# A change to a kernel

A Trainium2 kernel in Tile for eight cores. Each change is traced through the code before it is run; then its result is given, and at the end why.

## The inputs

From the reference program:

~~~python
D_MODEL = 1024
BATCH = 1
SEQ = 512
DEPTH = 1
CHUNK = 64
N_MEM = 256
EPS = 1e-6
NEG_INF = -1e30
N_NORMS = 6
BRANCH_DIM = D_MODEL // 2
N_BRANCH = 3
HEAD_DIM = 64
A_Q_HEADS = BRANCH_DIM // HEAD_DIM
A_KV_HEADS = 2
A_GROUP = A_Q_HEADS // A_KV_HEADS
A_Q_DIM = A_Q_HEADS * HEAD_DIM
A_KV_DIM = A_KV_HEADS * HEAD_DIM
WINDOW = 128
WINDOW_CHUNKS = WINDOW // CHUNK
ATT_BLOCK = 128
SGU_CHUNK = 128
SGU_GROUPS = 4
SGU_DIM = BRANCH_DIM
SGU_GROUP_DIM = SGU_DIM // SGU_GROUPS
POOL_WINDOWS = (2, 4, 8, 16)
POOL_GROUPS = 4
POOL_DIM = BRANCH_DIM
POOL_GROUP_DIM = POOL_DIM // POOL_GROUPS
IN_SIZES = (A_Q_DIM, A_KV_DIM, A_KV_DIM, SGU_DIM, SGU_DIM, POOL_DIM, N_BRANCH * D_MODEL)
IN_DIM = A_Q_DIM + 2 * A_KV_DIM + 2 * SGU_DIM + POOL_DIM + N_BRANCH * D_MODEL
MEM_HEADS = 4
MEM_HEAD_DIM = 128
MEM_DIM = MEM_HEADS * MEM_HEAD_DIM
D_FF = 4 * D_MODEL
kernel_name = "hybrid_gated_parallel_streaming_trunk"
_drawn_inputs = setup_float32
def setup_float32(seed: int = 0) -> dict:
    key = jax.random.key(0)
    ks = jax.random.split(key, 20)
    f32 = jnp.float32
    def dense(k, shape, fan_in):
        return jax.random.normal(k, shape, f32) * (fan_in ** -0.5)
    return {
        "x": jax.random.normal(ks[0], (BATCH, SEQ, D_MODEL), f32),
        "mem": jax.random.normal(ks[1], (BATCH, N_MEM, D_MODEL), f32),
        "g_norm": 1.0 + 0.1 * jax.random.normal(ks[2], (DEPTH, N_NORMS, D_MODEL), f32),
        "g_mem": 1.0 + 0.1 * jax.random.normal(ks[3], (DEPTH, D_MODEL), f32),
        "w_in": dense(ks[4], (DEPTH, D_MODEL, IN_DIM), D_MODEL),
        "attn_sinks": 0.5 * jax.random.normal(ks[5], (DEPTH, A_Q_HEADS), f32),
        "w_spatial": dense(ks[6], (DEPTH, SGU_GROUPS, SGU_CHUNK, SGU_CHUNK), SGU_CHUNK),
        "b_spatial": 1.0 + 0.1 * jax.random.normal(ks[7], (DEPTH, SGU_GROUPS, SGU_CHUNK), f32),
        "g_sgu": 1.0 + 0.1 * jax.random.normal(ks[8], (DEPTH, SGU_DIM), f32),
        "w_pool": dense(ks[9], (DEPTH, POOL_GROUPS, POOL_GROUP_DIM, POOL_GROUP_DIM), POOL_GROUP_DIM),
        "pool_scale": 1.0 + 0.1 * jax.random.normal(ks[10], (DEPTH, POOL_DIM), f32),
        "w_branch": dense(ks[11], (DEPTH, N_BRANCH, BRANCH_DIM, D_MODEL), BRANCH_DIM),
        "w_out": dense(ks[12], (DEPTH, D_MODEL, D_MODEL), D_MODEL),
        "w_q_mem": dense(ks[13], (DEPTH, D_MODEL, MEM_DIM), D_MODEL),
        "w_kv_mem": dense(ks[14], (DEPTH, D_MODEL, 2 * MEM_DIM), D_MODEL),
        "w_o_mem": dense(ks[15], (DEPTH, MEM_DIM, D_MODEL), MEM_DIM),
        "w_up": dense(ks[16], (DEPTH, D_MODEL, D_FF), D_MODEL),
        "w_down": dense(ks[17], (DEPTH, D_FF, D_MODEL), D_FF),
    }
def setup_float32(seed=0):
    import zlib
    import numpy as np
    out = dict(_drawn_inputs(seed))
    spreads = {}
    factors = {'attn_sinks': 23.983}
    for name, (base, spread) in spreads.items():
        noise = np.random.default_rng([zlib.crc32(name.encode()), seed]).standard_normal(out[name].shape)
        drawn = base * np.exp(spread * noise) if base else spread * noise
        out[name] = __import__('jax').numpy.asarray(drawn.astype(out[name].dtype))
    for name, factor in factors.items():
        out[name] = (out[name] * factor).astype(out[name].dtype)
    return out
def setup_inputs():
    return {k: jnp.asarray(v).astype(jnp.bfloat16) for k, v in setup_float32(0).items()}
~~~

## The kernel

This version passes the check below. Parts that the changes do not touch are left out, as marked.

~~~python
import concourse.bass as bass
from concourse import mybir
A8 = ("core_a", "core_b", "hbm")
A4 = ("core_a", "core_b")
BF = mybir.dt.bfloat16
F32R = mybir.dt.float32r
F32 = mybir.dt.float32
ACT = mybir.ActivationFunctionType
OP = mybir.AluOpType
AX = mybir.AxisListType
ENG = mybir.EngineType
G = [list(range(8))]
EPS = 1e-6
NEG = -1e30
def input_shard_spec():
    return {
        "attn_sinks": (None, A8),
        "w_spatial": (None, A4, None, None),
        "b_spatial": (None, A4, None),
        "g_sgu": (None, A8),
        "w_branch": (None, None, None, A8),
        "w_out": (None, A8, None),
        "w_kv_mem": (None, None, A8),
        "w_up": (None, None, A8),
        "w_down": (None, A8, None),
    }
def kernel(tc, ins, outs):
    nc = tc.nc
    with tc.sbuf_pool(name="sb", bufs=1) as sb, tc.sbuf_pool(name="wk", bufs=2) as wk, \
            tc.psum_pool(name="ps", bufs=5) as ps, tc.psum_pool(name="pt", bufs=2) as pt, \
            tc.psum_pool(name="pw", bufs=1) as pwp:
        xch = dict(
            sstA=sb.tile([128, 8, 4], F32, name="sstA", tag="sstA"),
            ycA=sb.tile([128, 8, 256], BF, name="ycA", tag="ycA"),
# ... lines 35 to 43 stand in the diff
        names = list(xch) + ["oA0b", "oA1b"]
        with tc.collective(replica_groups=G, shared_outs=[t[:] for t in xch.values()], sems=len(names)) as cc:
            def exch(nm, src, dst=None, **kw):
                dst, sem = xch[nm][:] if dst is None else dst, cc.sems[names.index(nm)]
                inc = cc.remote_dma_broadcast_einops(dst, src, remote_sem=sem, **kw)
                cc.wait_inc(sem, inc, acquire=[dst])
            with tc.manual_schedule(engines={ENG.PE, ENG.Activation, ENG.DVE, ENG.Pool, ENG.SP}):
                body(tc, nc, ins, ins["x"][0], outs[0], sb, wk, ps, pt, pwp, xch, exch)
AG = "R p f -> S p R f"
def body(tc, nc, ins, x, out, sb, wk, ps, pt, pwp, xch, exch):
    te, ve, se, ge, sp = nc.tensor, nc.vector, nc.scalar, nc.gpsimd, nc.sync
    def T(shape, dt, name, tag=None):
        return sb.tile(shape, dt, name=name, tag=tag or name)
    def W(shape, dt, name, tag, bufs=None):
        return wk.tile(shape, dt, name=name, tag=tag, **({"bufs": bufs} if bufs else {}))
    def P(name, dt=F32, cols=512):
        return ps.tile([128, cols], dt, name=name, tag="mm")
    def PT(name, dt=BF, cols=1024):
        return pt.tile([128, cols], dt, name=name, tag="tr")
    def after(dma, inst):
        tc.add_manual_dep(dma.ins, inst.ins.name,
                          mybir.DependencyInfo(mybir.DependencyClass.Sync, mybir.DependencyReason.DATA), reason="pace")
        return dma
    xt = T([128, 4, 1024], BF, "xt", "b1")
    gv_in = T([128, 128], BF, "gv_in")
    se.dma_start(out=gv_in[0:48, :], in_=ins["g_norm"][0].rearrange("j (k p) -> (j k) p", p=128))
    for i in range(4):
        sp.dma_start(out=xt[:, i, :], in_=x[i * 128:(i + 1) * 128, :])
    psc_in = T([4, 128], BF, "psc_in")
    se.dma_start(out=psc_in[:], in_=ins["pool_scale"][0].rearrange("(g p) -> g p", p=128))
    gmem = T([128, 8], BF, "gmem")
    pid = sp.partition_id()
    kvh = pid // 4
    win_v = ins["w_in"][0].rearrange("(k p) c -> p k c", p=128)
    wsv = T([128, 8, 64], BF, "wsv")
    wqk = T([128, 8, 128], BF, "wqk")
    wvc = T([128, 8, 128], BF, "wvc")
    wsu = T([128, 8, 64], BF, "wsu")
    wg = T([128, 8, 384], BF, "wg", "b3")
    def load_in(dst, col, n=64):
        return sp.dma_start(out=dst, in_=win_v[:, :, bass.ds(col, n)])
    load_in(wsv[:], pid * 64 + 1280)
    load_in(wqk[:, :, 0:64], pid * 64)
    load_in(wqk[:, :, 64:128], kvh * 64 + 512)
    load_in(wsu[:], pid * 64 + 768)
    load_in(wvc[:, :, 0:64], kvh * 64 + 640)
    load_in(wvc[:, :, 64:128], pid * 64 + 1792)
    for n in (0, 2):
        load_in(wg[:, :, n * 128:(n + 1) * 128], pid * 128 + (2304 + 1024 * n), 128)
    wpl = T([128, 4, 128], BF, "wpl")
    sp.dma_start(out=wpl[:], in_=ins["w_pool"][0].rearrange("g c d -> c g d"))
    wb = ins["w_branch"][0]
    wb2 = T([128, 4, 128], BF, "wb2")
    sp.dma_start(out=wb2[:], in_=wb[2].rearrange("(g c) d -> c g d", c=128))
    se.preload_act_table_set("exp_and_others")
    ident_f = T([128, 128], F32, "ident_f")
    ge.memset(ident_f[:], 0.0)
    ge.affine_select(out=ident_f[:], in_=ident_f[:], compare_op=OP.not_equal, fill=1.0, base=0,
                     pattern=[[-1, 128]], channel_multiplier=1)
    dts = T([128, 128], F32, "dts")
    ge.iota(dts[:], pattern=[[1, 128]], base=0, channel_multiplier=-1, allow_small_or_imprecise_dtypes=True)
    tp1 = T([128, 128], F32, "tp1")
    ge.iota(tp1[:], pattern=[[1, 128]], base=1, channel_multiplier=0, allow_small_or_imprecise_dtypes=True)
    sink = T([128, 1], BF, "sink")
    ge.dma_start(out=sink[:], in_=ins["attn_sinks"][0].partition_broadcast(128))
    mask = T([128, 2, 256], BF, "mask")
    ge.memset(mask[:], 0.0)
    ge.memset(mask[0:64, :, 192:256], NEG)
    ge.memset(mask[64:128, 1, 0:64], NEG)
    ge.memset(mask[:, 0, 0:128], NEG)
    gsgu = T([128, 64], BF, "gsgu")
    ge.dma_start(out=gsgu[:], in_=ins["g_sgu"][0].partition_broadcast(128))
    wsp = T([128, 128], BF, "wsp")
    ge.dma_start(out=wsp[:], in_=ins["w_spatial"][0, 0])
    bsp = T([1, 128], BF, "bsp")
    ge.dma_start(out=bsp[:], in_=ins["b_spatial"][0])
    ge.dma_start(out=gmem[:], in_=ins["g_mem"][0].rearrange("(p k) -> p k", k=8))
# ... lines 121 to 123 left out
    def warm(n, cols=512):
        for _ in range(n):
            te.matmul(pwm[0][:, 0:cols], wz[:, 0:128], wz[:, 0:cols], start=True, stop=True)
    warm(5)
    ones_f = T([128, 128], F32, "ones_f")
    ve.memset(ones_f[:], 1.0)
    nhalf = T([128, 4], F32, "nhalf")
    ve.memset(nhalf[:], -0.5)
    epst = T([128, 1], F32, "epst")
    ve.memset(epst[:], EPS)
# ... lines 134 to 140 left out
    ident = T([128, 128], BF, "ident")
    ve.tensor_copy(ident[:], ident_f[:])
    gcol = T([128, 52], F32, "gcol")
    rtp = T([128, 128], F32, "rtp")
    ve.reciprocal(rtp[:], tp1[:])
    ones_r = T([128, 128], F32R, "ones_r")
    ve.tensor_copy(ones_r[:], ones_f[:])
    pairm = T([128, 128], F32, "pairm")
    ve.tensor_copy(pairm[:, 0:64], ident_f[:, 64:128])
    ve.tensor_add(pairm[:, 0:64], pairm[:, 0:64], ident_f[:, 0:64])
    ve.tensor_copy(pairm[:, 64:128], pairm[:, 0:64])
    def gc(j):
        return gcol[:, j * 8:j * 8 + 8]
# ... lines 154 to 158 left out
    def sq(i):
        junk = W([128, 1024], BF, f"jx{i}", "junk")
        se.activation(junk[:], xt[:, i, :], ACT.Square, scale=1.0 / 32, accum_out=msx[:, i:i + 1])
    def xT(i):
        tp = PT(f"tpx{i}")
        for k in range(8):
            te.transpose(tp[:, k * 128:(k + 1) * 128], xt[:, i, k * 128:(k + 1) * 128], ident[:])
        return tp
    def xT3():
        tp, tpb = PT("tpx3"), P("tpx3b", BF, 1024)
        for k in (5, 6, 7, 0, 1, 2, 3, 4):
            te.transpose((tp if k < 5 else tpb)[:, k * 128:(k + 1) * 128], xt[:, 3, k * 128:(k + 1) * 128], ident[:])
        return tp, tpb
    def xev(i, tp, lo, hi):
        ve.tensor_tensor(out=hT[:, lo:hi, i * 128:(i + 1) * 128],
                         in0=tp[:, lo * 128:hi * 128].rearrange("p (k t) -> p k t", k=hi - lo),
                         in1=gc(0)[:, lo:hi].unsqueeze(2).broadcast_to([128, hi - lo, 128]), op=OP.mult)
    def row_factor(i):
        s2 = slice(i, i + 2)
        ge.tensor_scalar(out=msx[:, s2], in0=msx[:, s2], scalar1=EPS, scalar2=None, op0=OP.add)
        ge.tensor_tensor(out=rs[:, s2], in0=msx[:, s2], in1=nhalf[:, s2], op=OP.pow)
    def diag(eng, i):
        eng.tensor_scalar(out=dg[:, i, :], in0=ident_f[:], scalar1=rs[:, i:i + 1], scalar2=None, op0=OP.mult)
    def rsrow(i):
        te.matmul(prs[i // 2][:, 0:256], ones_r[:], dg[:, i:i + 2, :].rearrange("p i t -> p (i t)"), start=True, stop=True)
# ... lines 184 to 186 left out
    for i in range(4):
        if i == 0:
            tpg = PT("tpg")
            te.transpose(tpg[:, 0:48], gv_in[0:48, :], ident[0:48, 0:48])
            ve.tensor_copy(gcol[:, 0:48], tpg[:, 0:48])
        tp = xT(i) if i < 3 else xT3()
        sq(i)
        if i < 3:
            xev(i, tp, 0, 8)
        else:
            xev(i, tp[0], 0, 5)
            for k in range(5, 8):
                se.activation(hT[:, k, 384:512], tp[1][:, k * 128:(k + 1) * 128], ACT.Copy, scale=gcol[:, k:k + 1])
        if i == 1:
            row_factor(0)
            diag(ge, 0)
            diag(ge, 1)
# ... lines 204 to 210 left out
    ge.tensor_copy(wsel[:], wtab[:, bass.ds(ge.partition_id() // 2, 1), :])
    ge.tensor_scalar(out=tri[:], in0=dts[:], scalar1=0.0, scalar2=None, op0=OP.is_ge)
    tmpd = T([128, 128], F32, "tmpd")
    ge.tensor_scalar(out=tmpd[:], in0=dts[:], scalar1=wsel[:, 0:1], scalar2=None, op0=OP.is_lt)
    ge.tensor_mul(tri[:], tri[:], tmpd[:])
    ge.tensor_scalar(out=wm[:], in0=wsel[:, 0:1], scalar1=-128.0, scalar2=None, op0=OP.add)
    ge.tensor_scalar(out=tmpd[:], in0=tri[:], scalar1=wsel[:, 1:2], scalar2=None, op0=OP.mult)
    ge.tensor_sub(bandD[:], tmpd[:], ident_f[:])
    ge.tensor_scalar(out=bandE[:], in0=dts[:], scalar1=wm[:], scalar2=wsel[:, 1:2], op0=OP.is_lt, op1=OP.mult)
    ge.tensor_scalar(out=tmpc[:], in0=rtp[:], scalar1=wsel[:, 1:2], scalar2=None, op0=OP.max)
    ge.tensor_mul(tmpc[:], tmpc[:], tri[:])
    ge.tensor_sub(bandF[:], tmpc[:], ident_f[:])
    psv = P("psv")
    prs = [P(f"prs{h}") for h in range(2)]
    pqk = [P(f"pqk{h}") for h in range(2)]
# ... lines 226 to 247 left out
    se.copy(qT[:, 0:256], pqk[0][0:64, 0:256])
    se.copy(rsB[:, 0:256], prs[0][:, 0:256])
    ve.tensor_scalar(out=rs8[:], in0=rs[:], scalar1=0.125, scalar2=None, op0=OP.mult)
    ve.tensor_mul(kT[:, 0:256], pqk[0][64:128, 0:256], rsB[64:128, 0:256])
    se.copy(qT[:, 256:512], pqk[1][0:64, 0:256])
    se.copy(rsB[:, 256:512], prs[1][:, 0:256])
    ve.tensor_mul(kT[:, 256:512], pqk[1][64:128, 0:256], rsB[64:128, 256:512])
    pss = [P(f"pss{i}") for i in range(2)]
    def scores(n):
        o = pss[n // 2][:, (n % 2) * 256:(n % 2) * 256 + 256]
        te.matmul(o, ident[:], mask[:, 0 if n == 0 else 1, :], start=True, stop=False)
# ... lines 259 to 269 left out
    def sgu_gelu():
        ve.scalar_tensor_tensor(out=sv2[:], in0=sv2[:], scalar=1.0, in1=svv, op0=OP.add, op1=OP.mult)
        se.activation(sv2[:], sv2[:], ACT.Tanh, scale=GC)
    pvc = P("pvc")
# ... lines 274 to 277 left out
    ve.tensor_scalar(out=nsink[:], in0=sink[:], scalar1=-1.0, scalar2=None, op0=OP.mult)
# ... lines 279 to 286 left out
    def softmax_max(i):
        s2 = slice(2 * i, 2 * i + 2)
        ve.tensor_reduce(out=mx[:, s2], in_=pss[i][:].rearrange("p (n k) -> p n k", n=2), axis=AX.X, op=OP.max)
        ve.tensor_mul(mx[:, s2], mx[:, s2], rs8[:, s2])
        ve.tensor_scalar(out=negm[:, s2], in0=mx[:, s2], scalar1=-1.0, scalar2=nsink[:], op0=OP.mult, op1=OP.min)
    def softmax_exp(i):
        s2 = slice(2 * i, 2 * i + 2)
        for n in (2 * i, 2 * i + 1):
            se.activation(pa[:, n, :], pss[i][:, (n % 2) * 256:(n % 2) * 256 + 256], ACT.Exp,
                          scale=rs8[:, n:n + 1], bias=negm[:, n:n + 1], accum_out=sm[:, n:n + 1])
        se.activation(es[:, s2], negm[:, s2], ACT.Exp, bias=sinkf[:])
# ... lines 298 to 305 left out
    tpa = [PT(f"tpa{i}") for i in range(2)]
    pv_ = P("pv")
    ya = T([128, 256], BF, "ya")
    def vc_evac(i):
        ve.tensor_tensor(out=vc[:, i:i + 2, :], in0=pvc[:, i * 128:(i + 2) * 128].rearrange("p (t c) -> p t c", t=2),
                         in1=rs[:, i:i + 2].unsqueeze(2).broadcast_to([128, 2, 128]), op=OP.mult)
    def softmax_scale(i):
        s2 = slice(2 * i, 2 * i + 2)
        ve.tensor_add(sm[:, s2], sm[:, s2], es[:, s2])
        ve.reciprocal(rden[:, s2], sm[:, s2])
        for n in (2 * i, 2 * i + 1):
            ve.tensor_scalar(out=pa[:, n, :], in0=pa[:, n, :], scalar1=rden[:, n:n + 1], scalar2=None, op0=OP.mult)
    def paT_mm(i):
        for n in (2 * i, 2 * i + 1):
            for kh in range(2):
# ... lines 321 to 323 left out
                te.transpose(tpa[i][:, j * 128:(j + 1) * 128], pa[:, n, kh * 128:(kh + 1) * 128], ident[:])
    def paT_evac(i):
        lo = 128 if i == 0 else 0
        return ve.tensor_copy(paTf[:, i * 512 + lo:i * 512 + 512], tpa[i][:, lo:512])
# ... lines 328 to 336 left out
    def gate_mm(n, lo=0, hi=8):
        if n not in pgs:
            pgs[n] = P(f"pg{n}")
        for k in range(lo, hi):
            te.matmul(pgs[n][:], wg[:, k, n * 128:(n + 1) * 128], hT[:, k, :], start=k == 0, stop=k == 7)
    def gate_act(n):
        ve.tensor_mul(gth[:, n, :], pgs[n][:], rsB[:])
        se.activation(gate[:, n, :], gth[:, n, :], ACT.Tanh, scale=0.5)
# ... lines 345 to 348 left out
    def warm_gate(lo, hi):
        if 0 not in pgs:
            pgs[0] = pwp.tile([128, 512], F32, name="pg0", tag="pwm")
        gate_mm(0, lo, hi)
# ... lines 353 to 360 left out
    sp.dma_start(out=wbd[0:64], in_=wb[0:2].rearrange("b (r c) d -> c b r d", c=64))
    mt_ = T([128, 2, 1024], BF, "mt")
    sp.dma_start(out=mt_[:], in_=ins["mem"][0].rearrange("(i p) c -> p i c", p=128))
    wkv = T([128, 8, 128], BF, "wkv")
    sp.dma_start(out=wkv[:], in_=ins["w_kv_mem"][0].rearrange("(p k) c -> p k c", k=8))
    softmax_max(0)
    softmax_exp(0)
    ve.tensor_tensor(out=svf[:], in0=psv[:, 0:256].rearrange("p (t c) -> p t c", t=4),
                     in1=rs[:].unsqueeze(2).broadcast_to([128, 4, 64]), op=OP.mult)
    se.activation(sv2[:], svv, ACT.Square, scale=GA)
    softmax_max(1)
    softmax_exp(1)
    sgu_gelu()
    softmax_scale(0)
    warm_gate(0, 2)
    paT_mm(0)
    vc_evac(0)
    ve.scalar_tensor_tensor(out=gvv, in0=sv2[:], scalar=1.0, in1=svv, op0=OP.add, op1=OP.mult)
    se.activation(gsq[:], gv[:], ACT.Square)
    ge.tensor_scalar(out=gsh[:], in0=gsgu[:], scalar1=0.5, scalar2=None, op0=OP.mult)
    ge.tensor_mul(gvg[:], gv[:], gsh[:].unsqueeze(1).broadcast_to([128, 4, 64]))
    paT_evac(0)
    for tt in (2, 3):
        se.activation(vc[:, tt, :], pvc[:, tt * 128:(tt + 1) * 128], ACT.Copy, scale=rs[:, tt:tt + 1])
    softmax_scale(1)
    sst_ev = ve.tensor_reduce(out=sst[:], in_=gsq[:], axis=AX.X, op=OP.add)
    exch("sstA", sst[:], repeat=AG)
    sstA = xch["sstA"]
    ge.tensor_copy(wbd[64:128], wbd[0:64])
    psu = P("psu")
    for k in range(8):
        for th in range(2):
            te.matmul(psu[64 * th:64 * th + 64, 0:256], wsu[:, k, :], hT[:, k, th * 256:th * 256 + 256],
                      start=k == 0, stop=k == 7)
    warm_gate(2, 4)
    pvm(0)
    paT_mm(1)
    tps = PT("tps")
    te.transpose(tps[:, 0:128], wsp[:], ident[:])
    te.transpose(tps[:, 128:132], psc_in[:], ident[0:4, 0:4])
    for th in range(2):
        hp = slice(64 * th, 64 * th + 64)
        if th == 1:
            paT_evac(1)
        ve.tensor_mul(suf[hp, :], psu[hp, 0:256], rsB[hp, th * 256:th * 256 + 256])
    se.activation(su2[:], suf[:], ACT.Square, scale=GA)
    pp = P("pp")
    pool_mm()
    warm_gate(4, 6)
    pvm(1)
    yc = T([128, 256], BF, "yc")
    se.copy(yc[:], pp[:, 0:256])
    ya_ev = se.copy(ya[:], pv_[:, 0:256])
    exch("yaA", ya[:], repeat=AG)
    yaA = xch["yaA"]
    exch("ycA", yc[:], repeat=AG)
    ycA = xch["ycA"]
    ve.tensor_copy(wspT[:], tps[:, 0:128])
    ve.tensor_copy(gcol[:, 48:52], tps[:, 128:132])
    ve.memset(wspT[64:128, 0:64], 0.0)
    ve.scalar_tensor_tensor(out=su2[:], in0=su2[:], scalar=1.0, in1=suf[:], op0=OP.add, op1=OP.mult)
    se.activation(su2[:], su2[:], ACT.Tanh, scale=GC)
    ve.tensor_reduce(out=rsg[:], in_=sstA[:].rearrange("p r f -> p f r"), axis=AX.X, op=OP.add)
    ve.tensor_scalar(out=rsg[:], in0=rsg[:], scalar1=0.25 / 512, scalar2=EPS, op0=OP.mult, op1=OP.add)
    ge.tensor_tensor(out=rsg2[:], in0=rsg[:], in1=nhalf[:], op=OP.pow)
    ge.tensor_mul(wb2[:], wb2[:], gcol[:, 48:52].unsqueeze(2).broadcast_to([128, 4, 128]))
    warm_gate(6, 8)
    gate_act(0)
# ... lines 429 to 434 stand in the diff
    gb = [T([128, 512], BF, f"gb{j}") for j in range(2)]
    def load_gb(j):
        for h in range(2):
            sp.dma_start(out=gb[j][64 * h:64 * h + 64, :],
                         in_=ins["g_norm"][0, 2 * j + 1, h * 512:(h + 1) * 512].partition_broadcast(64))
    load_gb(0)
    tpw = PT("tpw")
    for g in range(4):
        te.transpose(tpw[:, g * 128:(g + 1) * 128], wpl[:, g, :], ident[:])
    gate_mm(2)
    wplT = T([128, 4, 2, 2, 64], BF, "wplT")
    for cp in range(2):
        se.copy(wplT[:, :, :, cp, :], tpw[:, 0:512].rearrange("p (g r c) -> p g r c", g=4, r=2))
    ve.tensor_mul(vn[:], gvg[:], rsg2[:].unsqueeze(2).broadcast_to([128, 4, 64]))
    ve.scalar_tensor_tensor(out=uT2[:], in0=su2[:], scalar=1.0, in1=suf[:], op0=OP.add, op1=OP.mult)
    gate_act(2)
    psp = P("psp")
    for th in range(2):
        o = psp[64 * th:64 * th + 64, 0:256]
        te.matmul(o.rearrange("p (n j) -> p n j", n=2), ones[:], bsp[:].unsqueeze(1).broadcast_to([1, 2, 128]), start=True, stop=False)
        for n in range(2):
            te.matmul(o[:, n * 128:n * 128 + 128], vn[:, 2 * th + n, :], wspT[:], start=False, stop=n == 1)
    yb = T([128, 256], BF, "yb")
    yb_ev = ve.scalar_tensor_tensor(out=yb[:], in0=psp[:, 0:256], scalar=0.5, in1=uT2[:], op0=OP.mult, op1=OP.mult)
    exch("ybA", yb[:], repeat=AG)
    ybA = xch["ybA"]
    wq = T([128, 8, 512], BF, "wq", "b1")
    wq_ld = sp.dma_start(out=wq[:], in_=ins["w_q_mem"][0].rearrange("(k p) c -> p k c", p=128))
    wom = T([128, 4, 1024], BF, "wom")
    after(wq_ld, yb_ev)
    mg = [T([128, 512], BF, f"mg{i}") for i in range(3)]
    mgb = T([128, 4, 8, 16], BF, "mgb")
    def branch(b, yA, w, last=False):
        pb = [P(f"pb{b}{th}") for th in range(2)]
        for R in range(8):
            for th in range(2):
                hp = slice(64 * th, 64 * th + 64)
                te.matmul(pb[th][:, 0:256], w[hp, R, :], yA[hp, R, :], start=R == 0, stop=R == 7)
        for th in range(2):
            sl = slice(th * 256, th * 256 + 256)
            ve.scalar_tensor_tensor(out=mg[b][:, sl], in0=gate[:, b, sl], scalar=1.0, in1=pb[th][:, 0:256],
                                    op0=OP.add, op1=OP.mult)
            if last:
# ... lines 478 to 483 stand in the diff
    e32 = T([128, 32], F32, "e32")
    ve.tensor_reduce(out=e32[:], in_=ident_f[:].rearrange("p (k j) -> p j k", k=4), axis=AX.X, op=OP.add)
    ve.tensor_add(selw[:, 48:64], e32[:, 0:16], e32[:, 16:32])
    blk = T([128, 4, 32], F32, "blk")
    ve.tensor_copy(blk[:], e32[:].unsqueeze(1).broadcast_to([128, 4, 32]))
    wpb = T([128, 8, 128], BF, "wpb")
    for hf in range(2):
        pw = P(f"pw{hf}")
        for q in range(4):
            R = hf * 4 + q
# ... lines 494 to 505 stand in the diff
            if lo <= m < hi:
                te.matmul(pd[:], l(q), w[:, h * 512:h * 512 + 512], start=m == 0, stop=m == len(terms) - 1)
        return pd
    def down_evac(dn, q, h, pd, scale):
        o = dn[:, q, h * 512:h * 512 + 512]
        if h == 0:
            return ve.tensor_scalar(out=o, in0=pd[:], scalar1=scale, scalar2=None, op0=OP.mult)
        return se.activation(o, pd[:], ACT.Copy, scale=scale)
    def down_send(dst, dn, q):
        exch(f"{dst}{q}", dn[:, q, :], rearrange="R (S j) f -> S (R j) f")
    dny = T([128, 4, 1024], BF, "dny", "b3")
    yterms = [(lambda q: mgb[:, q].rearrange("p s j -> p (s j)"), wos)]
    for q in range(4):
        pds = [down_half("y", q, h, yterms) for h in range(2)]
# ... lines 520 to 633 stand in the diff
    for c in range(4):
# ... lines 635 to 713 stand in the diff
                      rl[:].rearrange("p (s q j) -> p s q j", s=8, q=4))
    fterms = [(lambda q, m=m: ht[:, m, q].rearrange("p s j -> p (s j)"), wdn[:, m]) for m in range(4)]
    dnf = T([128, 4, 1024], BF, "dnf", "b3")
    ov = out[0].rearrange("(r i t) (c f) -> i c t r f", r=8, i=2, c=4)
    st = [{}, {}]
    def tail_sum(i):
        z = pt.tile([128, 512], F32, name=f"pz{i}", tag="tr")
        for qq in range(2):
            for c in range(4):
                te.matmul(z[32 * c:32 * c + 32, 0:256], selw[:, 48 - 16 * qq:80 - 16 * qq],
                          xch[f"dA{2 * i + qq}"][:, c * 256:(c + 1) * 256], start=qq == 0, stop=qq == 1)
        ssq = T([128, 1], F32, f"ssq{i}")
# ... lines 726 to 738 stand in the diff
        ve.scalar_tensor_tensor(out=xo[:], in0=st[i]["u"][:], scalar=st[i]["r"][:], in1=x2p[:, i, :], op0=OP.mult, op1=OP.add)
        st[i]["xo"] = xo
    def tail_send(i):
        for v in range(2):
            hp = slice(64 * v, 64 * v + 64)
            exch(f"oA{i}{'b' * v}", st[i]["xo"][hp, :], dst=xch[f"oA{i}"][hp], repeat=AG)
    def tail_store(i):
        for v in range(2):
            for c in range(2):
                (sp, se)[c if i else 0].dma_start(out=ov[i, 2 * v + c], in_=xch[f"oA{i}"][64 * v + 32 * c:64 * v + 32 * c + 32, :, :])
    for q in range(4):
        if q < 3:
            pds = [down_half("f", q, 0, fterms)]
        else:
            pds = [down_half("f", q, 0, fterms, 0, 2)]
            tail_sum(0)
            down_half("f", q, 0, fterms, 2, 4, pds[0])
            tail_norm(0)
        down_evac(dnf, q, 0, pds[0], 1.0)
        if q == 3:
            tail_out(0)
        pds.append(down_half("f", q, 1, fterms))
        down_evac(dnf, q, 1, pds[1], 1.0)
        down_send("dA", dnf, q)
    tail_send(0)
    tail_store(0)
    tail_sum(1)
    tail_norm(1)
    tail_out(1)
    tail_send(1)
    tail_store(1)
~~~

## The check

Each version is built for the chip and then run in the instruction-level simulator with its race detector on. The run must end, and the outputs must be finite and agree with the reference within bounds. A version can fail by a data race, a semaphore race, a deadlock, NaN or inf, wrong values, a read of memory that it has not written, or a refusal by the build. The simulator fills memory that was never written with NaN and refuses most reads of bytes that still belong to an earlier tile. Tile gives a tile its slot at its first write; tiles of one tag take their slots in the order in which the code first writes them, while other ready work may be reordered; a deadlock over slots is found when the kernel is built. The race detector takes semaphore waits and drains, with what follows from them, as order. Queue order serves between TensorE's matmuls and transposes, except in the row-tile case below; on another engine it does not order a compute instruction's write after an earlier compute instruction's read, whatever the distance. It also counts as data races, when nothing orders them, two engines on one PSUM bank and 32-partition quadrant, reads included; two matmuls from different row tiles of one tiling mode into one bank and quadrant; and two Pool instructions in which different Q7 cores both read or both write the same 16 partitions, the cores being counted from each operand's start partition. A wait on an engine's compute instruction covers its earlier compute instructions. Most reads of SBUF or PSUM bytes last written under another tensor's name are refused, padding included.

## Change 1, to the kernel above

~~~diff
--- before.py
+++ after.py
@@ -35,9 +35,7 @@
             ybA=sb.tile([128, 8, 256], BF, name="ybA", tag="ybA"),
             yaA=sb.tile([128, 8, 256], BF, name="yaA", tag="yaA"),
             kvA=sb.tile([128, 8, 256], BF, name="kvA", tag="kvA"),
-            hfA0=sb.tile([128, 8, 128], BF, name="hfA0", tag="hfA0"),
-            hfA2=sb.tile([128, 8, 128], BF, name="hfA2", tag="hfA2"),
-            hfA1=sb.tile([128, 8, 256], BF, name="hfA1", tag="hfA1"),
+            **{f"hfA{v}": sb.tile([128, 8, 128], BF, name=f"hfA{v}", tag=f"hfA{v}") for v in range(4)},
             **{f"{c}A{q}": sb.tile([128, 1024], BF, name=f"{c}A{q}", tag=f"{c}A{q}") for c in "ed" for q in range(4)},
             **{f"oA{i}": sb.tile([128, 8, 256], BF, name=f"oA{i}", tag=f"oA{i}") for i in range(2)},
         )
@@ -429,6 +427,15 @@
     pwm[0] = pwp.tile([128, 512], F32, name="pwm2", tag="pwm")
     wos = T([128, 1024], BF, "wos")
     after(sp.dma_start(out=wos[:], in_=ins["w_out"][0]), ya_ev)
+    gmemf = T([128, 8], F32, "gmemf")
+    ve.tensor_copy(gmemf[:], gmem[:])
+    msm = T([128, 2], F32, "msm")
+    rsm = T([128, 2], F32, "rsm")
+    mT = T([128, 8, 256], BF, "mT")
+    dgm = T([128, 2, 128], F32R, "dgm")
+    def mem_sq(i):
+        junk = W([128, 1024], BF, f"jm{i}", "junk")
+        se.activation(junk[:], mt_[:, i, :], ACT.Square, scale=1.0 / 32, accum_out=msm[:, i:i + 1])
     xr = T([128, 512], BF, "xr")
     for h in range(2):
         sp.dma_start(out=xr[64 * h:64 * h + 64, :], in_=x[bass.ds(pid * 64, 64), h * 512:(h + 1) * 512])
@@ -478,6 +485,7 @@
                 ve.tensor_tensor(out=mgb[:, :, 4 * th:4 * th + 4].rearrange("p q s j -> p s q j"),
                                  in0=mg[b][:, sl].rearrange("p (s q j) -> p s q j", s=4, q=4),
                                  in1=mg[2][:, sl].rearrange("p (s q j) -> p s q j", s=4, q=4), op=OP.add)
+    mem_sq(0)
     branch(0, yaA, wbd[:, 0])
     selw = T([128, 112], BF, "selw")
     ve.memset(selw[:], 0.0)
@@ -494,12 +502,29 @@
             te.matmul(pw[:, q * 128:(q + 1) * 128], wplT[:, R // 2, R % 2, :, :].rearrange("p a c -> p (a c)"),
                       wb2[:, R // 2, :], start=True, stop=True)
         se.copy(wpb[:, hf * 4:hf * 4 + 4, :].rearrange("p r d -> p (r d)"), pw[:])
+    mem_sq(1)
+    ge.tensor_scalar(out=msm[:], in0=msm[:], scalar1=EPS, scalar2=None, op0=OP.add)
+    ge.tensor_tensor(out=rsm[:], in0=msm[:], in1=nhalf[:, 0:2], op=OP.pow)
+    for i in range(2):
+        ge.tensor_scalar(out=dgm[:, i, :], in0=ident_f[:], scalar1=rsm[:, i:i + 1], scalar2=None, op0=OP.mult)
     gate_mm(1)
     gate_act(1)
     branch(2, ycA, wpb)
     ve.tensor_add(mg[2][:], mg[0][:], mg[2][:])
-    se.preload_act_table_set("natural_log_exp_and_others")
+    se.preload_act_table_set("abs_reciprocal_sqrt_and_small")
     branch(1, ybA, wbd[:, 1], last=True)
+    tpm_ = []
+    for i in range(2):
+        tp = PT(f"tpm{i}")
+        mv = mt_[:, i, :].rearrange("t (p k) -> t k p", k=8)
+        for k in range(8):
+            te.transpose(tp[:, k * 128:(k + 1) * 128], mv[:, k, :], ident[:])
+        tpm_.append(tp)
+    prsm = P("prsm")
+    te.matmul(prsm[:, 0:256], ones_r[:], dgm[:].rearrange("p i t -> p (i t)"), start=True, stop=True)
+    rsmB = T([128, 256], F32, "rsmB")
+    for k in range(8):
+        se.activation(mT[:, k, 0:128], tpm_[0][:, k * 128:(k + 1) * 128], ACT.Copy, scale=gmemf[:, k:k + 1])
     def down_half(nm, q, h, terms, lo=0, hi=8, pd=None):
         pd = pd or P(f"pd{nm}{q}{h}")
         for m, (l, w) in enumerate(terms):
@@ -520,114 +545,74 @@
         for h in range(2):
             y_ev = down_evac(dny, q, h, pds[h], 0.5)
         down_send("eA", dny, q)
-    after(sp.dma_start(out=wom[:], in_=ins["w_o_mem"][0].rearrange("(k p) c -> p k c", p=128)), y_ev)
-    load_gb(1)
-    def exp_ln(r, src, bias):
-        se.activation(r, src, ACT.Ln, scale=1.0 / 1024, bias=bias)
-        se.activation(r, r, ACT.Exp, scale=-0.5)
-    def sums(nm, cols, n):
+    se.copy(rsmB[:], prsm[:, 0:256])
+    ve.tensor_tensor(out=mT[:, :, 128:256], in0=tpm_[1][:].rearrange("p (k t) -> p k t", k=8),
+                     in1=gmem[:].unsqueeze(2).broadcast_to([128, 8, 128]), op=OP.mult)
+    def rsqrt(r, src, scale=1.0 / 1024):
+        se.activation(r, src, ACT.Abs_reciprocal_sqrt, scale=scale, bias=epst[:])
+    def sums(nm, cols):
         pr = P(f"pr{nm}")
-        te.matmul(pr[:, 0:n], pairm[:], cols, start=True, stop=True)
+        for i, c in enumerate(cols):
+            te.matmul(pr[:, 0:1], pairm[:], c, start=i == 0, stop=i == len(cols) - 1)
         return pr
-    def square_sum(nm, src, acc):
-        junk = W([128, 512], BF, f"j{nm}", "junk5")
-        se.activation(junk[:], src, ACT.Square, accum_out=acc)
-    xs_ = T([128, 1], F32, "xs_")
-    xx = T([128, 1], F32, "xx")
-    square_sum("xr", xr[:], xs_[:])
-    pxx = sums("xx", xs_[:], 1)
-    ve.tensor_copy(xx[:], pxx[:, 0:1])
-    msm = T([128, 2], F32, "msm")
-    rsm = T([128, 2], F32, "rsm")
-    mT = T([128, 8, 256], BF, "mT")
-    dgm = T([128, 2, 128], F32R, "dgm")
-    for i in range(2):
-        tp = PT(f"tpm{i}")
-        mv = mt_[:, i, :].rearrange("t (p k) -> t k p", k=8)
-        for k in range(8):
-            te.transpose(tp[:, k * 128:(k + 1) * 128], mv[:, k, :], ident[:])
-        ve.tensor_tensor(out=mT[:, :, i * 128:(i + 1) * 128], in0=tp[:].rearrange("p (k t) -> p k t", k=8),
-                         in1=gmem[:].unsqueeze(2).broadcast_to([128, 8, 128]), op=OP.mult)
-        junk = W([128, 1024], BF, f"jm{i}", "junk")
-        se.activation(junk[:], mt_[:, i, :], ACT.Square, scale=1.0 / 32, accum_out=msm[:, i:i + 1])
-    ge.tensor_scalar(out=msm[:], in0=msm[:], scalar1=EPS, scalar2=None, op0=OP.add)
-    ge.tensor_tensor(out=rsm[:], in0=msm[:], in1=nhalf[:, 0:2], op=OP.pow)
-    y1 = P("y1")
-    for q in range(4):
-        for h in range(2):
-            te.matmul(y1[64 * h:64 * h + 64, :], selw[:, 48 - 16 * q:112 - 16 * q], xch[f"eA{q}"][:, h * 512:h * 512 + 512],
-                      start=q == 0, stop=q == 3)
-    def rowproj(nm, lhs, w, nk):
-        o = P(nm)
-        for k in range(nk):
+    def squares(nm, srcs):
+        acc = T([128, 2], F32, f"s{nm}")
+        for i, src in enumerate(srcs):
+            junk = W([128, 256], BF, f"j{nm}{i}", "je")
+            se.activation(junk[:], src, ACT.Square, accum_out=acc[:, i:i + 1])
+        return [acc[:, i:i + 1] for i in range(2)]
+    def residual(nm, ys, g, xin, gj, dst, each=None, fill=(0, 0)):
+        u = W([128, 512], F32, f"u{nm}", "rt")
+        hb = W([128, 512], BF, f"hb{nm}", "hb")
+        r = T([128, 2], F32, f"r{nm}")
+        s = squares(f"{nm}0", [y[:, 0:256] for y in ys])
+        sl = [slice(i * 256, i * 256 + 256) for i in range(2)]
+        for i in range(2):
+            ve.tensor_mul(u[:, sl[i]], ys[i][:, 0:256], g[:, sl[i]])
+        warm(fill[0])
+        p0 = sums(f"{nm}0", s)
+        rsqrt(r[:, 0:1], p0[:, 0:1])
+        warm(fill[1])
+        for i in range(2):
+            ve.scalar_tensor_tensor(out=hb[:, sl[i]], in0=u[:, sl[i]], scalar=r[:, 0:1], in1=xin[:, sl[i]], op0=OP.mult, op1=OP.add)
+        for i in range(2):
+            tp = PT(f"tp{nm}{i}")
+            for j in range(2):
+                te.transpose(tp[:, j * 128:(j + 1) * 128], hb[:, (2 * i + j) * 128:(2 * i + j + 1) * 128], ident[:])
+            tv = tp[:, 0:256].rearrange("p (j h t) -> p h j t", j=2, h=2)
+            gv_ = gc(gj).rearrange("p (h i j) -> p i h j", h=2, i=2)[:, i]
+            for hs in ((slice(0, 1), slice(1, 2)) if each else (slice(0, 2),)):
+                n = hs.stop - hs.start
+                ve.tensor_tensor(out=dst[:, i, hs], in0=tv[:, hs], in1=gv_[:, hs].unsqueeze(3).broadcast_to([128, n, 2, 64]), op=OP.mult)
+                if each:
+                    each(i, hs.start)
+        s2 = squares(f"{nm}1", [hb[:, sl[i]] for i in range(2)])
+        def factors():
+            p1 = sums(f"{nm}1", s2)
+            rsqrt(r[:, 1:2], p1[:, 0:1])
+            return r[:, 1:2]
+        def full(xo):
+            ve.scalar_tensor_tensor(out=xo[:], in0=u[:], scalar=r[:, 0:1], in1=xin[:], op0=OP.mult, op1=OP.add)
+        return full, factors
+    y1 = [P(f"y1{i}") for i in range(2)]
+    def y1_sum(q):
+        for i in range(2):
             for h in range(2):
-                te.matmul(o[64 * h:64 * h + 64, :], lhs[:, k, :], w[:, k, h * 512:(h + 1) * 512],
-                          start=k == 0, stop=k == nk - 1)
-        return o
-    def residual_norm(nm, y, g, xin, xx, xo, gj, dst, each=None, fill=0, mid=None, mid2=None):
-        s = T([128, 3], F32, f"s{nm}")
-        r = T([128, 2], F32, f"r{nm}")
-        w = T([128, 4], F32, f"w{nm}")
-        u = W([128, 512], F32, f"u{nm}", "rt")
-        ju = W([128, 512], F32, f"ju{nm}", "ju")
-        square_sum(f"{nm}0", y, s[:, 0:1])
-        ve.tensor_scalar(out=w[:, 0:1], in0=xx, scalar1=1.0 / 1024, scalar2=EPS, op0=OP.mult, op1=OP.add)
-        ve.tensor_scalar(out=w[:, 1:2], in0=xx, scalar1=-1.0, scalar2=None, op0=OP.mult)
-        ve.tensor_mul(u[:], y, g[:])
-        warm(2)
-        p0 = sums(f"{nm}0", s[:, 0:1], 1)
-        if mid:
-            mid()
-        else:
-            warm(3)
-        square_sum(f"{nm}1", u[:], s[:, 1:2])
-        ve.scalar_tensor_tensor(out=ju[:], in0=u[:], scalar=2.0, in1=xin[:], op0=OP.mult, op1=OP.mult, accum_out=s[:, 2:3])
-        exp_ln(r[:, 0:1], p0[:, 0:1], epst[:])
-        if mid2:
-            se.copy(rsmB[:], pkv[:, 256:512])
-        p1 = sums(f"{nm}1", s[:, 1:3], 2)
-        warm(fill)
-        tot = T([128, 2], F32, f"tot{nm}")
-        ve.tensor_copy(tot[:], p1[:, 0:2])
-        ve.scalar_tensor_tensor(out=w[:, 2:3], in0=tot[:, 0:1], scalar=r[:, 0:1], in1=tot[:, 1:2], op0=OP.mult, op1=OP.add)
-        ve.scalar_tensor_tensor(out=w[:, 2:3], in0=w[:, 2:3], scalar=r[:, 0:1], in1=w[:, 1:2], op0=OP.mult, op1=OP.max)
-        exp_ln(r[:, 1:2], w[:, 2:3], w[:, 0:1])
-        if mid2:
-            mid2()
-        ve.scalar_tensor_tensor(out=xo[:], in0=u[:], scalar=r[:, 0:1], in1=xin[:], op0=OP.mult, op1=OP.add)
-        hb = W([128, 512], BF, f"hb{nm}", "hb")
-        ve.tensor_scalar(out=hb[:], in0=xo[:], scalar1=r[:, 1:2], scalar2=None, op0=OP.mult)
-        tp = PT(f"tp{nm}")
-        for j in range(4):
-            te.transpose(tp[:, j * 128:(j + 1) * 128], hb[:, j * 128:(j + 1) * 128], ident[:])
-        for h in range(2):
-            ve.tensor_tensor(out=dst[:, 4 * h:4 * h + 4, :],
-                             in0=tp[:, 0:512].rearrange("p (j h t) -> p h j t", j=4, h=2)[:, h],
-                             in1=gc(gj)[:, 4 * h:4 * h + 4].unsqueeze(2).broadcast_to([128, 4, 64]), op=OP.mult)
-            if each:
-                each(h)
-        ve.tensor_sub(w[:, 3:4], w[:, 2:3], w[:, 1:2])
-        return w[:, 3:4]
-    x1 = T([128, 512], F32, "x1")
-    hmT = T([128, 8, 64], BF, "hmT")
+                te.matmul(y1[i][64 * h:64 * h + 64, 0:256], selw[:, 48 - 16 * q:112 - 16 * q],
+                          xch[f"eA{q}"][:, h * 512 + i * 256:h * 512 + i * 256 + 256], start=q == 0, stop=q == 3)
+    for q in range(3):
+        y1_sum(q)
     pkv = P("pkv")
-    rsmB = T([128, 256], F32, "rsmB")
     kv = T([128, 256], BF, "kv")
-    def kv_mm():
-        for k in range(8):
-            te.matmul(pkv[:, 0:256], wkv[:, k, :], mT[:, k, :], start=k == 0, stop=k == 7)
-        for i in range(2):
-            ge.tensor_scalar(out=dgm[:, i, :], in0=ident_f[:], scalar1=rsm[:, i:i + 1], scalar2=None, op0=OP.mult)
-        te.matmul(pkv[:, 256:512], ones_r[:], dgm[:].rearrange("p i t -> p (i t)"), start=True, stop=True)
-    def kv_out():
-        nonlocal_ev.append(ve.tensor_mul(kv[:], pkv[:, 0:256], rsmB[:]))
-    nonlocal_ev = []
-    xx1 = residual_norm("a", y1[:], gb[0], xr, xx[:], x1, 2, hmT, fill=5, mid=kv_mm, mid2=kv_out)
+    for k in range(8):
+        te.matmul(pkv[:, 0:256], wkv[:, k, :], mT[:, k, :], start=k == 0, stop=k == 7)
+    kv_ev = ve.tensor_mul(kv[:], pkv[:, 0:256], rsmB[:])
     exch("kvA", kv[:], repeat=AG)
     kvA = xch["kvA"]
+    after(sp.dma_start(out=wom[:], in_=ins["w_o_mem"][0].rearrange("(k p) c -> p k c", p=128)), kv_ev)
+    load_gb(1)
     wup = T([128, 8, 512], BF, "wup")
-    wup_ld = sp.dma_start(out=wup[:], in_=ins["w_up"][0].rearrange("(k p) c -> p k c", p=128))
-    after(wup_ld, nonlocal_ev[0])
+    sp.dma_start(out=wup[:], in_=ins["w_up"][0].rearrange("(k p) c -> p k c", p=128))
     wdn = T([128, 4, 1024], BF, "wdn", "b2")
     sp.dma_start(out=wdn[:], in_=ins["w_down"][0].rearrange("(k p) c -> p k c", p=128))
     g5 = T([128, 256], BF, "g5")
@@ -635,79 +620,104 @@
         sp.dma_start(out=g5[32 * c:32 * c + 32, :], in_=ins["g_norm"][0, 5, c * 256:(c + 1) * 256].partition_broadcast(32))
     x2d = nc.dram_tensor("x2d", [64, 1024], F32)
     x2p = T([128, 2, 256], F32, "x2p", "rsB")
+    y1_sum(3)
+    x1 = T([128, 512], F32, "x1")
+    hmT = T([128, 2, 2, 2, 64], BF, "hmT")
+    full, factors = residual("a", y1, gb[0], xr, 2, hmT, fill=(2, 2))
+    def k_of(i, h, j):
+        return h * 4 + i * 2 + j
+    KO = [(i, h, j) for i in range(2) for h in range(2) for j in range(2)]
     pq = P("pq")
-    for h in range(4):
-        for k in range(8):
-            te.matmul(pq[:, h * 64:(h + 1) * 64], wq[:, k, h * 128:(h + 1) * 128], hmT[:, k, :], start=k == 0, stop=k == 7)
+    for n, (i, h, j) in enumerate(KO):
+        for hd in range(4):
+            te.matmul(pq[:, hd * 64:(hd + 1) * 64], wq[:, k_of(i, h, j), hd * 128:(hd + 1) * 128], hmT[:, i, h, j, :],
+                      start=n == 0 and hd == 0, stop=n == 7 and hd == 3)
+    ra = factors()
+    se.preload_act_table_set("exp_and_others")
     qm = T([128, 4, 64], BF, "qm")
     ve.tensor_copy(qm[:].rearrange("p h t -> p (h t)"), pq[:, 0:256])
+    sc = 128.0 ** -0.5
+    rsc = T([128, 2], F32, "rsc")
+    ve.tensor_scalar(out=rsc[:, 0:1], in0=ra, scalar1=sc, scalar2=None, op0=OP.mult)
+    ve.tensor_scalar(out=rsc[:, 1:2], in0=ra, scalar1=-sc, scalar2=None, op0=OP.mult)
+    pms = [P(f"pms{b}") for b in range(2)]
+    for b in range(2):
+        for a in range(2):
+            te.matmul(pms[b][64 * a:64 * a + 64, 0:256], qm[:, 2 * a + b, :], kvA[:, 2 * a + b, :], start=True, stop=True)
     tpv = PT("tpv")
     for h in range(4):
         for m in range(2):
             j = h * 2 + m
             te.transpose(tpv[:, j * 128:(j + 1) * 128], kvA[:, 4 + h, m * 128:(m + 1) * 128], ident[:])
+    warm(3)
     vm = T([128, 4, 2, 128], BF, "vm")
-    se.copy(vm[:].rearrange("p h m d -> p (h m d)"), tpv[:])
-    pms = P("pms")
-    for h in range(4):
-        a, b = h // 2, h % 2
-        te.matmul(pms[64 * a:64 * a + 64, b * 256:(b + 1) * 256], qm[:, h, :], kvA[:, h, :], start=True, stop=True)
-    warm(5)
     mm = T([128, 2], F32, "mm_")
-    sc = 128.0 ** -0.5
-    ve.tensor_reduce(out=mm[:], in_=pms[:].rearrange("p (b m) -> p b m", b=2), axis=AX.X, op=OP.max)
-    ve.tensor_scalar(out=mm[:], in0=mm[:], scalar1=-sc, scalar2=None, op0=OP.mult)
     pm = T([128, 2, 256], BF, "pm")
     sms = T([128, 2], F32, "sms")
     rds = T([128, 2], F32, "rds")
+    pmT = T([128, 2, 2, 2, 64], BF, "pmT")
+    oT = T([128, 4, 64], BF, "oT")
     for b in range(2):
-        se.activation(pm[:, b, :], pms[:, b * 256:(b + 1) * 256], ACT.Exp, scale=sc, bias=mm[:, b:b + 1], accum_out=sms[:, b:b + 1])
-    ve.reciprocal(rds[:], sms[:])
+        ve.tensor_reduce(out=mm[:, b:b + 1], in_=pms[b][:, 0:256], axis=AX.X, op=OP.max)
+        ve.tensor_mul(mm[:, b:b + 1], mm[:, b:b + 1], rsc[:, 1:2])
+        se.activation(pm[:, b, :], pms[b][:, 0:256], ACT.Exp, scale=rsc[:, 0:1], bias=mm[:, b:b + 1], accum_out=sms[:, b:b + 1])
+    se.preload_act_table_set("abs_reciprocal_sqrt_and_small")
+    se.copy(vm[:].rearrange("p h m d -> p (h m d)"), tpv[:])
     for b in range(2):
+        ve.reciprocal(rds[:, b:b + 1], sms[:, b:b + 1])
         ve.tensor_scalar(out=pm[:, b, :], in0=pm[:, b, :], scalar1=rds[:, b:b + 1], scalar2=None, op0=OP.mult)
-    tpm = PT("tpm")
+        tpm = PT(f"tpmm{b}")
+        for m in range(2):
+            te.transpose(tpm[:, m * 128:(m + 1) * 128], pm[:, b, m * 128:(m + 1) * 128], ident[:])
+        ve.tensor_copy(pmT[:, b].rearrange("p m a t -> p (m a t)"), tpm[:, 0:256])
     for b in range(2):
-        for m in range(2):
-            j = b * 2 + m
-            te.transpose(tpm[:, j * 128:(j + 1) * 128], pm[:, b, m * 128:(m + 1) * 128], ident[:])
-    pmT = T([128, 2, 2, 2, 64], BF, "pmT")
-    ve.tensor_copy(pmT[:].rearrange("p b m a t -> p (b m a t)"), tpm[:, 0:512])
-    po = P("po")
-    for h in range(4):
-        a, b = h // 2, h % 2
-        for m in range(2):
-            te.matmul(po[:, h * 64:(h + 1) * 64], vm[:, h, m, :], pmT[:, b, m, a, :], start=m == 0, stop=m == 1)
-    oT = T([128, 4, 64], BF, "oT")
-    ve.tensor_copy(oT[:].rearrange("p h t -> p (h t)"), po[:, 0:256])
-    warm(1)
-    ym = rowproj("ym", oT, wom, 4)
+        po = P(f"po{b}")
+        for a in range(2):
+            for m in range(2):
+                te.matmul(po[:, a * 64:(a + 1) * 64], vm[:, 2 * a + b, m, :], pmT[:, b, m, a, :], start=m == 0, stop=m == 1)
+        ve.tensor_copy(oT[:].rearrange("p (a b) t -> p b a t", b=2)[:, b], po[:, 0:128].rearrange("p (a t) -> p a t", a=2))
+    full(x1)
+    ym = [P(f"ym{i}") for i in range(2)]
+    for i in range(2):
+        for n, k in enumerate((0, 2, 1, 3)):
+            for h in range(2):
+                c0 = h * 512 + i * 256
+                te.matmul(ym[i][64 * h:64 * h + 64, 0:256], oT[:, k, :], wom[:, k, c0:c0 + 256], start=n == 0, stop=n == 3)
     x2 = T([128, 512], F32, "x2")
-    hfm = T([128, 8, 64], BF, "hfm")
-    HF = {0: (0, 2), 2: (2, 4), 1: (4, 8)}
-    def hf_send(h):
-        for p in ((0, 2), (1,))[h]:
-            lo, hi = HF[p]
-            exch(f"hfA{p}", hfm[:, lo:hi, :].rearrange("p k t -> p (k t)"), repeat=AG)
-    residual_norm("c", ym[:], gb[1], x1, xx1, x2, 4, hfm,
-                  hf_send, fill=5)
+    hfm = T([128, 2, 2, 2, 64], BF, "hfm")
+    def hf_send(i, h):
+        exch(f"hfA{2 * i + h}", hfm[:, i, h].rearrange("p j t -> p (j t)"), repeat=AG)
+    full, factors = residual("c", ym, gb[1], x1, 4, hfm, hf_send, fill=(2, 3))
+    full(x2)
     for h in range(2):
         sp.dma_start(out=x2d[:, h * 512:h * 512 + 512], in_=x2[64 * h:64 * h + 64, :])
     for c in range(4):
         sp.dma_start(out=x2p[32 * c:32 * c + 32, :, :], in_=x2d[:, c * 256:(c + 1) * 256].rearrange("(i t) f -> t i f", i=2))
-    warm(6)
+    warm(4)
     ht = T([128, 4, 4, 8, 16], BF, "ht")
     pu = [P(f"pu{m}") for m in range(4)]
-    def up(m, p):
-        lo, hi = HF[p]
-        hfA = xch[f"hfA{p}"][:].rearrange("p r (k t) -> p r k t", k=hi - lo)
-        for k in range(lo, hi):
-            te.matmul(pu[m][:].rearrange("p (r t) -> p r t", r=8), wup[:, k, m * 128:(m + 1) * 128], hfA[:, :, k - lo, :],
-                      start=k == 0, stop=k == 7)
-    for p in (0, 2):
-        for m in range(4):
-            up(m, p)
+    def up(m, i, h):
+        hfA = xch[f"hfA{2 * i + h}"][:].rearrange("p r (k t) -> p r k t", k=2)
+        for j in range(2):
+            te.matmul(pu[m][:].rearrange("p (r t) -> p r t", r=8), wup[:, k_of(i, h, j), m * 128:(m + 1) * 128], hfA[:, :, j, :],
+                      start=(i, h, j) == KO[0], stop=(i, h, j) == KO[-1])
     for m in range(4):
-        up(m, 1)
+        up(m, 0, 0)
+    rc = factors()
+    pR = P("pR")
+    R1 = T([128, 2], F32, "R1")
+    R2 = T([128, 2], F32, "R2")
+    R4 = T([128, 2], F32, "R4")
+    for m in range(4):
+        up(m, 0, 1)
+    for i in range(2):
+        te.matmul(pR[:, i:i + 1], blk[32 * i:32 * i + 32].rearrange("p k j -> p (k j)"), rc[32 * i:32 * i + 32, :], start=True, stop=True)
+    ve.tensor_copy(R1[:], pR[:, 0:2])
+    ve.tensor_mul(R2[:], R1[:], R1[:])
+    ve.scalar_tensor_tensor(out=R4[:], in0=R2[:], scalar=1.0 / 1024, in1=R2[:], op0=OP.mult, op1=OP.mult)
+    for m in range(4):
+        up(m, 1, 0)
+        up(m, 1, 1)
         rl = W([128, 512], BF, f"rl{m}", "rl")
         se.activation(rl[:], pu[m][:], ACT.Relu)
         ve.tensor_mul(ht[:, m].rearrange("p q s j -> p s q j"), rl[:].rearrange("p (s q j) -> p s q j", s=8, q=4),
@@ -726,13 +736,13 @@
         junk = W([128, 256], BF, f"je{i}", "je")
         se.activation(junk[:], z[:, 0:256], ACT.Square, accum_out=ssq[:])
         u = T([128, 256], F32, f"ue{i}")
-        ve.tensor_mul(u[:], z[:, 0:256], g5[:])
+        ve.scalar_tensor_tensor(out=u[:], in0=z[:, 0:256], scalar=R2[:, i:i + 1], in1=g5[:], op0=OP.mult, op1=OP.mult)
         st[i].update(ssq=ssq, u=u)
     def tail_norm(i):
         pr = P(f"pre{i}")
         te.matmul(pr[:, 0:1], blk[:].rearrange("p k j -> p (k j)"), st[i]["ssq"][:], start=True, stop=True)
         r = T([128, 1], F32, f"re{i}")
-        exp_ln(r[:], pr[:, 0:1], epst[:])
+        rsqrt(r[:], pr[:, 0:1], R4[:, i:i + 1])
         st[i]["r"] = r
     def tail_out(i):
         xo = T([128, 256], BF, f"xo{i}")
~~~

### Trace

1. The hunks in order.
 - `xch`: the three `hfA` tiles become four [128, 8, 128] tiles. `names` and `cc.sems` grow by one.
 - Before `xr`: `gmemf`, `msm`, `rsm`, `mT`, `dgm` and `mem_sq` move up.
 - Around the branches: `mem_sq(0)`, `mem_sq(1)`, the Pool work on `msm`/`rsm`/`dgm`, another activation table set, `tpm_` transposes (tag "tr"), `prsm` (tag "mm") and half of `mT` on ScalarE.
 - After the `eA` sends: `rsmB`, the other half of `mT`, then `rsqrt`, `sums`, `squares`, `residual`, `y1` split in two tiles, and `pkv`.
 - Memory attention: `pq` with a new loop order, scores in `pms[0]`/`pms[1]`, `po0`/`po1`, `ym0`/`ym1`.
 - Up projection: `up(m, i, h)`, `rc`, a new PSUM tile `pR`, and `R1`, `R2`, `R4`.
 - Tail: `R2` scales `u`, `R4` scales the inverse root.

2. Memory norm. `mem_sq(i)` writes `msm[:, i:i + 1]` by `accum_out`. Pool adds EPS to both columns, raises to -0.5 into `rsm`, and writes `dgm`. `prsm` multiplies `ones_r` by `dgm`, so every partition holds rsm over 256 columns. `se.copy(rsmB[:], prsm[:, 0:256])` is the only read, and `kv = pkv * rsmB` has one PSUM input. Pool touches SBUF only. Are all parts of `mT` written? ScalarE writes columns 0:128 for k 0 to 7, VectorE writes 128:256 for all k. Complete, before `pkv`.

3. The four `hfA` tiles. Each takes `hfm[:, i, h]`, which is 2*64 = 128 columns, and the destination row is 128 wide. Index 2*i+h runs over 0, 1, 2, 3, and `up` reads the same index as "p r (k t)" with k=2. Semaphores come from `names.index`, one per name. The layouts agree.

4. Does the chunk order match the weights? `hb` column block 2i+j of partition half h is feature chunk h*4+2i+j. The transpose gives (j, h, t) inside a block `tp` of 256 columns, with t of 64, and the rearrange "p (j h t) -> p h j t" makes it (h, j, t). `k_of` returns h*4+i*2+j, and the gain view `"p (h i j) -> p i h j"` picks the same. First (0,0,0) is 0, middle (1,0,0) is 2, last (1,1,1) is 7. Agreement.

5. `pq`: is a group's partial sum lost? `start=n == 0 and hd == 0` clears the bank bits once. For n=0, hd=1 to 3 have start False and find clear bits, so they overwrite their own columns; n=1 to 7 add. This is the idiom the Trainium skill's PSUM page gives for groups in one bank with disjoint columns. `sums` uses one column with start at i=0, stop at i=1, so it is one plain group.

6. Late normalisation. `hb` lacks the second factor, so the scores need `ra` per token. `pms[b]` has token t on partition 64a+t, and `pairm` gives both halves the same sum, so `rsc` fits by partition. The maximum is multiplied by `rsc[:, 1:2]`, which is -sc*ra, and Exp uses scale `rsc[:, 0:1]`. Consistent. For the feed-forward, relu squared scales by rc squared, `u` gets `R2`, and the root gets scale `R2*R2/1024` with bias EPS. The algebra holds.

7. Slots of "mm" (5). Late stretch: `pu0` to `pu3` take four, `prc1` the fifth, and `pR` needs one more. `prc1` is freed by `rsqrt(r[:, 1:2], p1[:, 0:1])` on ScalarE, which does not depend on `pR`. The four `pu` tiles are read by Relu after `up(m, 1, 1)`, later in PE order than `pR`, but `pR` does not wait for them. No cycle. Attention: `pq`, `pra1`, `pms0`, `pms1`, then `po0`; all earlier readers precede. No cycle there either.

8. Row tiles now, in the matmuls with fewer than 128 contraction partitions. `branch` puts the contraction on `hp`, 64 rows, but each half writes its own `pb[th]`. The new `y1`, `ym` and `pms` groups contract over all 128 partitions and differ only in output partitions, hence column tiles.

9. `pR` is the remaining one:
`te.matmul(pR[:, i:i + 1], blk[32 * i:32 * i + 32]..., rc[32 * i:32 * i + 32, :], start=True, stop=True)`.
For i=0 the operands start at partition 0, K=32, so the row tile is 0. For i=1 they start at partition 32, row tile 32. Both have 128 output columns in the stationary operand, so one tiling mode, 32 by 128. Both write `pR` on partitions 0 to 127: column 0 at byte 0, column 1 at byte 4, the same bank and all four quadrants.

10. Does something order the two? They are adjacent in the TensorE queue and share the same inputs: `blk`, written long before, and `rc`, which one ScalarE instruction produces. The second has no wait that the first does not already satisfy. No read of `pR` stands between them; `ve.tensor_copy(R1[:], pR[:, 0:2])` follows both. Tile gives two TensorE instructions queue order only, and that does not cover different row tiles of one tiling mode writing one bank and quadrant. The Trainium skill on PSUM says two TensorE writes from different row tiles of one tiling mode into one bank and quadrant collide, with silently wrong sums even at one or two columns. The suspicion follows through: an unordered pair of PSUM writes.

11. Remaining places. The values would come out: 32c+j receives rc[32i+j], which matches `x2p`. `tail_sum` contracts over 128 rows. A tile name, `tpa0`, is used again by `residual("a", ...)`; the printed lines do not show that names must be unique, and the older tile's readers are long done. `full(x1)` reads `u`, tag "rt" with two buffers, before the second `residual` writes its own.

12. Weighing. The pair in `pR` exists on every schedule, since no dependency separates the two matmuls; the reused name is only a possible build complaint. Layouts, factors and slots closed. The forecast is a data race on the `pR` bank between the row tile at 0 and the one at 32.

Verdict before the run: it fails with a data race (chance of passing: 6 in 100).

### Result

The version failed with a data race.

~~~text
concourse.bass_interp.WorkerRaceCondition: Worker process crashed during simulation: 1 (exit code 1), 2 (exit code 1), 3 (exit code 1), 4 (exit code 1), 6 (exit code 1), 7 (exit code 1)
Worker 1 raised bass_rust.PsumBankConflict: PSUM bank conflict (core 0): PE WRITE(pR_1061) and the earlier PE WRITE(pR_1061) both use PSUM bank 2, partitions 0-31, and nothing orders them: the earlier instruction is PE instruction #842 and engine PE is only synchronized with PE instructions through #825. PSUM collision: two Tensor Engine matmuls from different row tiles (stationary operands at SBUF partitions 0 and 32, tiling mode 32x128) write the same PSUM bank quadrant (partitions 0-127 and 0-127) without ordering. The PE array runs different row tiles of one tiling mode concurrently; on tr [cut]
Prior Instruction I-1073 :  PE Matmult wait:S[Activation_88]>=63 out=[dt.float32@pR_1061_set:[[512, 128], [1, 1]]] in=[dt.float32@rc_991_set+1:[[2, 32], [1, 1]], dt.float32@blk_649_set:[[128, 32], [1, 128]]] start_tensor_calc=True stop_tensor_calc=True tile_size=(32, 128) tile_position=(0, 0)  layer=timed_kernel
Current Instruction I-1074 :  PE Matmult out=[dt.float32@pR_1061_set+1:[[512, 128], [1, 1]]] in=[dt.float32@rc_991_set+65:[[2, 32], [1, 1]], dt.float32@blk_649_set+4096:[[128, 32], [1, 128]]] start_tensor_calc=True stop_tensor_calc=True tile_size=(32, 128) tile_position=(32, 0)  update:S[PE_88]+=10 layer=timed_kernel
Prior Instruction Traceback:
File "kernel.py", line 49, in kernel
body(tc, nc, ins, ins["x"][0], outs[0], sb, wk, ps, pt, pwp, xch, exch)
File "kernel.py", line 714, in body
te.matmul(pR[:, i:i + 1], blk[32 * i:32 * i + 32].rearrange("p k j -> p (k j)"), rc[32 * i:32 * i + 32, :], start=True, stop=True)
~~~

## Trying a fix

Steps 9 and 10 found this fault: PE I-1073 and I-1074 write `pR` with K=32 at tile positions (0, 0) and (32, 0), bank 2, unordered. A repair needs a single row tile: zero-filled selector columns let one K=128 matmul fill both columns.

~~~diff
--- before.py
+++ after.py
@@ -709,8 +709,11 @@
     R2 = T([128, 2], F32, "R2")
     R4 = T([128, 2], F32, "R4")
+    rcm = T([128, 2], F32, "rcm")
+    ve.memset(rcm[:], 0.0)
+    for i in range(2):
+        ve.tensor_copy(rcm[32 * i:32 * i + 32, i:i + 1], rc[32 * i:32 * i + 32, :])
     for m in range(4):
         up(m, 0, 1)
-    for i in range(2):
-        te.matmul(pR[:, i:i + 1], blk[32 * i:32 * i + 32].rearrange("p k j -> p (k j)"), rc[32 * i:32 * i + 32, :], start=True, stop=True)
+    te.matmul(pR[:, 0:2], blk[:].rearrange("p k j -> p (k j)"), rcm[:], start=True, stop=True)
     ve.tensor_copy(R1[:], pR[:, 0:2])
     ve.tensor_mul(R2[:], R1[:], R1[:])
~~~

One matmul over all 128 rows leaves no second row tile on the `pR` bank. Zeros outside rows 32i to 32i+31 of column i keep output row 32c+j equal to `rc[32i+j]`. `rcm` adds 8 bytes of data per partition and no PSUM slot; its copies wait only for `rc`, so no cycle arises. The remaining risk is a later fault in the tail that the early stop hid, or the SBUF total. Chance of passing: 86 in 100.

The patched version passed the check.

The run confirms that a single K=128 matmul clears the conflict and that nothing later in the patched version fails; it was not run on a chip. The patch cures the fault, for the row tile at 32 is gone, and gives up only the two short matmuls. "A repair needs a single row tile" is false: separate banks or an ordering wait would also do. "its copies wait only for `rc`" is false: they also follow `ve.memset(rcm[:], 0.0)`.

## Why change 1 failed

The deciding rule is in the Trainium skill's PSUM page and the stated check: queue order does not order TensorE writes from different row tiles of one tiling mode into one bank and quadrant. Before the change these lines had no `pR`: `residual_norm` applied the second factor to `hb` on VectorE, and the 64-row halves in `branch` each had their own `pb[th]`.

On a chip the sums could come out wrong: the PSUM page measured silently wrong sums at 1-2 columns. This kernel on a chip: not run.

The trace in hindsight. Steps 9 and 10 decided it. Step 11 is right that the name `tpa0` is used again, by `f"tp{nm}{i}"` in `residual("a", ...)`; its doubt about unique names is settled by the build having produced a program. Step 7's order "`pq`, `pra1`, `pms0`, `pms1`, then `po0`" is right: `factors` calls `sums(f"{nm}1", s2)`, which makes `pra1`. Step 1 is wrong in two details: `gmemf` does not "move up", since the diff adds it as a new tile, and neither does `mem_sq`, a new function around lines that stood inline; nothing rests on this. Steps 8 and 9 call `pR` "the remaining one" among the matmuls with fewer than 128 contraction partitions, but the first matmul into `psp`, with `bsp`, contracts over one partition; the change leaves it alone, and the verdict does not rest on it. The build settles step 7's slot question, and the patched version, which takes no further PSUM slot, ran to the end with right values, as steps 4 and 6 and the value claim of step 11 expected.

To carry over. When a change adds matmuls that contract over fewer than 128 partitions, compare the operands' start partitions: different row tiles of one tiling mode need separate PSUM banks or quadrants, or an ordering wait or an explicit drain, because TensorE queue order does not cover them. Zero-filled operand rows that allow one full contraction avoid the second row tile.
